# A change to a kernel

A Trainium2 kernel in Tile. Each change is traced through the code before it is run; then its result is given, and at the end why.

## The inputs

From the reference program:

~~~python
D_MODEL = 1024
BATCH = 1
SEQ = 512
DEPTH = 1
DEC_BATCH = 8
DEC_SEQ = 1
PAST_LEN = 4096
PAGE_SIZE = 128
GM_WIDTH = D_MODEL
GM_GROUPS = 4
GM_GROUP_DIM = GM_WIDTH // GM_GROUPS
GM_CHUNK = 128
RET_HEADS = 4
RET_DK = D_MODEL // RET_HEADS
RET_DV = 2 * RET_DK
RET_QK = RET_HEADS * RET_DK
RET_V = RET_HEADS * RET_DV
RET_CHUNK = 128
ROPE_BASE = 10000.0
D_FF = 4 * D_MODEL
EPS = 1e-6
IN_WIDTH = 2 * GM_WIDTH + 2 * RET_QK + 2 * RET_V + 2 * D_MODEL
SPLITS = [GM_WIDTH, 2 * GM_WIDTH, 2 * GM_WIDTH + RET_QK, 2 * GM_WIDTH + 2 * RET_QK,
          2 * GM_WIDTH + 2 * RET_QK + RET_V, 2 * GM_WIDTH + 2 * RET_QK + 2 * RET_V]
kernel_name = "hybrid_gmlp_retention_decoder_step"
_first_inputs = setup_inputs
_narrow_inputs = setup_inputs
~~~

The reference program's inputs, by name, type and shape:

~~~text
x_prompt: float32 [1, 512, 1024]
x_sample: float32 [8, 1, 1024]
state_ret: float32 [1, 8, 4, 256, 512]
norm_mix_g: float32 [1, 1024]
w_in: float32 [1, 1024, 10240]
b_gate: float32 [1, 2048]
gm_ln_g: float32 [1, 1024]
gm_ln_b: float32 [1, 1024]
gm_w_s: float32 [1, 4, 128, 128]
gm_b_s: float32 [1, 4, 128]
w_proj_gm: float32 [1, 1024, 1024]
w_proj_ret: float32 [1, 2048, 1024]
w_out: float32 [1, 1024, 1024]
norm_ffn_g: float32 [1, 1024]
w_up: float32 [1, 1024, 4096]
w_down: float32 [1, 4096, 1024]
norm_final_g: float32 [1024]
~~~

## The kernel

This version passes the check below. Parts that the changes do not touch are left out, as marked.

~~~python
from contextlib import ExitStack
import numpy as np
import concourse.bass as bass
import concourse.tile as tile
from concourse import mybir
from concourse._compat import with_exitstack
F32 = mybir.dt.float32
R = mybir.dt.float32r
AF = mybir.ActivationFunctionType
ALU = mybir.AluOpType
PSUM = bass.MemoryType.PSUM
DRAM = bass.MemoryType.DRAM
P = 128
DM = 1024
SEQ = 512
NS = 8
HC = 260
NH = 4
DK = 256
DV = 512
FF = 4096
EPS = 1e-6
PAST = 4096
N_WARM = 22
LA = 4
PRODS = ("1", "2", "4", "6", "5", "7", "3")
STEPS = ((4, 1, 1, 1), (2, 2, 2, 1), (2, 2, 3, 0))
WHERE = {"1": (0, 0), "2": (4, 0), "4": (4, 128), "7": ("s", 0), "5": ("s", 1), "6": ("s", 2), "3": ("s", 3)}
OPERAND = {"5": 0, "1": 1, "2": 2, "3": 3, "7": 4, "6": 5, "4": 6}
NC = 8
GAPS = ((7, 7, 1, 12, 9), (7, 4, 5, 3, 4), (7, 3, 3, 5, 11), (8, 5, 14, 4, 7))
U0, V0, Q0, K0, VR0, GR0, GA0, GB0 = 0, 1024, 2048, 3072, 4096, 6144, 8192, 9216
def f32(ap):
    return ap.bitcast(F32)
def ffn_order():
    for b, qs in ((0, "15"), (1, "1"), (0, "23647"), (1, PRODS[1:])):
        for q in qs:
            yield "u", b, q
    for c in range(1, NC):
        for i in range(2):
            b = 2 * c + i
            p, d = [("u", b, q) for q in PRODS], [("d", c - 1, 4 * i + n) for n in range(4)]
            for n, k in enumerate(STEPS[0 if b == 2 else 2 if b == 2 * NC - 1 else 1]):
                yield from p[:k]
                del p[:k]
                yield d[n]
    for m in range(8):
        yield "d", NC - 1, m
def ccols(c):
    return c // 2, (c % 2) * 128
@with_exitstack
def trunk_kernel(ctx: ExitStack, tc: tile.TileContext, t: dict, o: dict):
    nc = tc.nc
    V, S, PE, G = nc.vector, nc.scalar, nc.tensor, nc.gpsimd
    gam = [1.0 - 2.0 ** (-5.0 - h) for h in range(NH)]
    base = ctx.enter_context(tc.tile_pool(name="base", bufs=1))
    ps_mm = ctx.enter_context(tc.tile_pool(name="ps_mm", bufs=2, space=PSUM))
    psx = ExitStack()
    ps_s = psx.enter_context(tc.tile_pool(name="ps_s", bufs=1, space=PSUM))
    ps_x = psx.enter_context(tc.tile_pool(name="ps_x", bufs=2, space=PSUM))
    dram = ctx.enter_context(tc.tile_pool(name="dram", bufs=1, space=DRAM))
    h1_d = dram.tile([8, P, 2 * HC], F32, name="h1_d")
    gb_d = dram.tile([8, P, 2 * HC], F32, name="gb_d")
    row_d = [dram.tile([NS, 1024], F32, name=f"row_d{h}") for h in range(NH)]
    w_in = t["w_in"][0]
    tasks, done = [], set()
    def advance(T):
        try:
            w = next(T[0])
            T[1] = 1 if w is None else w
            return True
        except StopIteration:
            return False
    def spawn(g, now=True):
        T = [g, 1]
        if not now or advance(T):
            tasks.append(T)
    def micro():
        for T in list(tasks):
            if isinstance(T[1], int):
                T[1] -= 1
                if T[1] > 0:
                    continue
            elif not T[1]():
                continue
            if not advance(T):
                tasks.remove(T)
    def has(*keys):
        return lambda: all(k in done for k in keys)
    def until(*keys):
        n = 0
        while not has(*keys)():
            micro()
            n += 1
            assert n < 2000, [k for k in keys if k not in done]
    blocks, halves, sums_of = [], [], set()
    def add_block(src, uses):
        blocks.append(src)
        halves.extend((len(blocks) - 1, k0, c0, label) for label, k0, c0 in uses)
    def add_run(w, c, n, label, i0=0):
        for i in range(0, n, 2):
            add_block(w[:, c + 128 * i:c + 128 * (i + 2)],
                      [(f"{label}{i0 + i + j}", 4 * kh, 128 * j) for j in range(2) for kh in range(2)])
    def add_pb(h):
        for i in range(2):
            add_block(t["w_proj_ret"][0][DV * h:DV * (h + 1), 512 * i:512 * (i + 1)],
                      [(f"pb{h}_{4 * i + j}", 0, 128 * j) for j in range(4)])
    def build_stream():
        add_block(w_in[:, V0:V0 + 256], [(f"v{j}", 4 * kh, 128 * j) for kh in range(2) for j in range(2)])
        add_run(w_in, V0 + 256, 6, "v", 2)
        add_run(w_in, U0, 8, "u")
# ... lines 112 to 126 left out
        for kind, b, q in ffn_order():
            if kind == "u":
                if (kind, b) not in where:
                    where[kind, b] = len(blocks)
                    sums_of.add(len(blocks))
                    blocks.append(t["w_up"][0][:, 256 * b:256 * (b + 1)])
                halves.append((where[kind, b], *WHERE[q], f"up{b}_{q}"))
            else:
                if (kind, b, q // 4) not in where:
                    where[kind, b, q // 4] = len(blocks)
                    blocks.append(t["w_down"][0][512 * b:512 * (b + 1), 512 * (q // 4):512 * (q // 4 + 1)])
                halves.append((where[kind, b, q // 4], 0, 128 * (q % 4), f"dn{b}_{q}"))
    build_stream()
    raw_t, wt, sum_t = {}, {}, {}
    reads = [len({"s1", "s2", "s3", "s4"}) if b in sums_of else 0 for b in range(len(blocks))]
    for b, k0, _, _ in halves:
        reads[b] += k0 != "s"
    st = {"blk": 0, "split": 0, "use": 0, "sums": 0, "wpool": lambda i: (base, LA + 1)}
    def load_to(b, need=0):
        while st["blk"] <= min(b, len(blocks) - 1):
            i = st["blk"]
            src = blocks[i]
            if i >= 3 and reads[i - 3]:
                assert i > need, i
                return
            raw = base.tile([P, src.shape[0] // P, src.shape[1]], F32, tag="raw", bufs=3, name="raw")
            src = src.rearrange("(k p) c -> p k c", p=P)
            raw_t[i] = raw
            st["blk"] += 1
            if i == 0:
                return raw, src
            nc.sync.dma_start(out=raw, in_=src)
    def sums(b):
        while st["sums"]:
            yield
        st["sums"] = 4
        raw = raw_t[b]
        q11, q12, q21, q22 = (raw[:, k:k + 4, c:c + 128] for c in (0, 128) for k in (0, 4))
        z = sum_t[b] = st["spool"].tile([P, 4, 4, 128], F32, tag="sums", name="sums")
# ... lines 166 to 171 left out
    def split(i):
        b, k0, c0, _ = halves[i]
        load_to(b + (2 if i and halves[i - 1][0] == b else 1), b)
        if b in sums_of and b not in sum_t:
            sum_t[b] = None
            spawn(sums(b), now=False)
        pool, bufs = st["wpool"](i)
        wh = pool.tile([P, 4, 128], R, tag="wh", bufs=bufs, name="wh")
        wl = pool.tile([P, 4, 128], R, tag="wl", bufs=bufs, name="wl")
        if k0 == "s":
            yield has(("sum", b, c0))
            src = sum_t[b][:, c0]
        else:
            src = raw_t[b][:, k0:k0 + 4, c0:c0 + 128]
        S.activation(out=wh, in_=src, func=AF.Copy)
        yield
        V.tensor_tensor(out=wl, in0=src, in1=f32(wh), op=ALU.subtract)
        reads[b] -= k0 != "s"
        st["sums"] -= k0 == "s"
        wt[i] = (wh, wl)
    def split_to(n):
        while st["split"] <= min(n, len(halves) - 1):
            spawn(split(st["split"]))
            st["split"] += 1
    def take(label):
        i = st["use"]
        assert halves[i][3] == label, (halves[i], label)
        split_to(i + LA)
        while i not in wt:
            micro()
        st["use"] += 1
        return wt.pop(i)
    def prod(ps, w2, j, k, x2, hhs, first, last):
        (wh, wl), (xh_, xl_) = w2, x2
        for q, (w, x) in enumerate(((wh, xh_), (wh, xl_), (wl, xh_))):
            for hh in hhs:
                PE.matmul(ps[:, hh, :HC], lhsT=w[:, j, :], rhs=x[:, k, hh, :],
                          start=(first and q == 0), stop=(last and q == 2))
    def half(ps, label, x2, k0, first, last, need=None):
        w2 = take(label)
        for j in range(4):
            micro()
            if need is not None:
                until((need, k0 + j))
            prod(ps, w2, j, k0 + j, x2, (0, 1), first and j == 0, last and j == 3)
    def mm_tile():
        return ps_mm.tile([P, 2, 512], F32, tag="mm", name="mm")
    def x_tile():
        return ps_x.tile([P, 4, 128], F32, tag="x", name="xps")
    def item(label, x2, need=None, ps=None):
        ps = mm_tile() if ps is None else ps
        half(ps, label, x2, 0, True, False, need)
        half(ps, label, x2, 4, False, True, need)
        return ps
    def tmp():
        return base.tile([P, 2, HC], F32, tag="tmp", bufs=4, name="tmp")
    def tmp4():
        r = base.tile([P, 2 * HC], F32, tag="m4", bufs=2, name="tmp4")
        return r[:, :512].rearrange("p (a b) -> p a b", a=4)
    def hilo(oh, ol, src):
        S.activation(out=oh, in_=src, func=AF.Copy)
        yield
        V.tensor_tensor(out=ol, in0=src, in1=f32(oh), op=ALU.subtract)
    def flat(z):
        return z.rearrange("p h c -> p (h c)")
    def hs8(z):
        return z.rearrange("p (h s) -> p h s", h=2)
    def halves_of(pt):
        return pt.rearrange("p (h a) b -> p h (a b)", h=2)
    gm = ExitStack()
    xp = ExitStack()
    xpool = xp.enter_context(tc.tile_pool(name="xpool", bufs=1, side="right"))
    gpool = gm.enter_context(tc.tile_pool(name="gpool", bufs=1))
    ident = base.tile([P, P], F32, name="ident")
    xT = gpool.tile([P, 8, 2, HC], F32, tag="gu", name="xT")
    vec = base.tile([P, 40], F32, name="vec")
    raw0, src0 = load_to(0)
    def x_in(a, b):
        nc.sync.dma_start(out=xT[:, a:b], in_=t["xT"][:, a:b])
    def w_in0(a, b):
        nc.sync.dma_start(out=raw0[:, a:b], in_=src0[:, a:b])
# ... lines 253 to 263 left out
    g_mix, g_ffn, b_gate, g_fin = vec[:, 0:8], vec[:, 8:16], vec[:, 16:32], vec[:, 32:40]
    ones = base.tile([P, P], F32, name="ones")
    V.memset(ones, 1.0)
    warm = ones.bitcast(mybir.dt.bfloat16)
    neghalf = base.tile([P, 8], F32, name="neghalf")
    G.memset(neghalf, -0.5)
    S.activation(out=neghalf, in_=neghalf, func=AF.Copy)
    ps_w = ps_s.tile([P, 2, 512], F32, tag="st", name="ps_w")
    for i in range(N_WARM):
        PE.matmul(ps_w[:, i % 2, :256], lhsT=warm[:, :P], rhs=warm, start=True, stop=True)
    xh = xpool.tile([P, 8, 2, HC], R, name="xh")
    xl = xpool.tile([P, 8, 2, HC], R, name="xl")
    X = (xh, xl)
    fw = [(base.tile([P, 4, 128], R, tag="wh", bufs=LA + 1, name="wh"),
           base.tile([P, 4, 128], R, tag="wl", bufs=LA + 1, name="wl")) for _ in range(4)]
    st["split"] = st["use"] = 4
    reads[0] = 0
    def first_split(k0, n):
        for j in range(2):
            wh, wl = fw[2 * (k0 // 4) + j]
            ks = slice(k0 % 4, k0 % 4 + n)
            src = raw0[:, k0:k0 + n, 128 * j:128 * (j + 1)]
            S.activation(out=wh[:, ks], in_=src, func=AF.Copy)
            V.tensor_tensor(out=wl[:, ks], in0=src, in1=f32(wh[:, ks]), op=ALU.subtract)
# ... lines 288 to 290 left out
        S.activation(out=xh[:, k], in_=xT[:, k], func=AF.Copy, scale=g_mix[:, k:k + 1])
        V.scalar_tensor_tensor(out=xl[:, k], in0=xT[:, k], scalar=g_mix[:, k:k + 1], in1=f32(xh[:, k]),
                               op0=ALU.mult, op1=ALU.subtract)
        if k == 0:
            first_split(0, 2)
    cbig = base.tile([P, 544], F32, name="cbig")
# ... lines 297 to 301 left out
    sel = base.tile([P, 8], R, name="sel")
    cosr = xpool.tile([P, 2, HC], F32, name="cosr")
    sinr = xpool.tile([P, 2, HC], F32, name="sinr")
    nc.scalar.dma_start(out=cosr, in_=t["c_cos"])
    nc.scalar.dma_start(out=sinr, in_=t["c_sin"])
    def rsqrt_mean(dst, src, scale, n=P):
        V.tensor_scalar(out=dst, in0=src, scalar1=scale, scalar2=EPS, op0=ALU.mult, op1=ALU.add)
        G.tensor_tensor(out=dst, in0=dst, in1=neghalf[:n, :dst.shape[-1]], op=ALU.pow)
    def bcast_rows(rs, out, lag, banks):
        dg = base.tile([P, 2 * HC], F32, tag="m4", bufs=2, name="dg")
# ... lines 312 to 314 left out
        V.tensor_scalar(out=dg[:NS, 512:520], in0=ident[:NS, :NS], scalar1=rs[:NS, 4:5], scalar2=None, op0=ALU.mult)
        yield lag
        pa, pb = banks()
        PE.matmul(pa, lhsT=ones, rhs=dg[:, :512], start=True, stop=True)
        PE.matmul(pb[:, :8], lhsT=ones[:NS, :], rhs=dg[:NS, 512:520], start=True, stop=True)
        yield 2
        V.tensor_copy(out=out[:, :, 0:256], in_=pa.rearrange("p (h a) -> p h a", h=2))
        V.tensor_copy(out=out[:, :, 256:HC], in_=hs8(pb[:, :8]))
    rb = base.tile([P, 2, HC], F32, tag="rb", name="rb")
    def x_banks():
        return [x_tile().rearrange("p a b -> p (a b)") for _ in range(2)]
    rst = base.tile([P, 5], F32, name="rst")
    def token_rsqrt(pool, sq, key, lag, banks):
        rs = rst
        sqs = pool.tile([P, 8], F32, name="sqs")
        V.memset(rs, 1.0)
        V.tensor_copy(out=hs8(sqs), in_=sq[:, :, 256:HC])
        yield lag[0]
        pt, _ = banks()
        for c in range(4):
            hh, off = ccols(c)
            PE.matmul(pt[:, c:c + 1], lhsT=sq[:, hh, off:off + 128], rhs=ones[:, 0:1], start=True, stop=True)
        PE.matmul(pt[:NS, 4:5], lhsT=sqs, rhs=ones[:, 0:1], start=True, stop=True)
        yield
        V.tensor_copy(out=rs[:, 0:4], in_=pt[:, 0:4])
        V.tensor_copy(out=rs[:NS, 4:5], in_=pt[:NS, 4:5])
        rsqrt_mean(rs, rs, 1.0 / DM)
        yield lag[1]
        yield from bcast_rows(rs, rb, lag[2], banks)
        done.add(key)
    def x_norm():
        sq = gpool.tile([P, 2, HC], F32, tag="sw", name="xsq")
# ... lines 347 to 354 left out
        V.tensor_tensor(out=cosr, in0=cosr, in1=rb, op=ALU.mult)
        V.tensor_tensor(out=sinr, in0=sinr, in1=rb, op=ALU.mult)
        S.activation(out=sel, in_=cbig[:, 536:544], func=AF.Copy)
        V.tensor_tensor(out=kd, in0=kd, in1=rst[:, 0:4].unsqueeze(1).to_broadcast([P, NH, 4]), op=ALU.mult)
    def scaled(ps):
        z = tmp()
        V.tensor_tensor(out=z, in0=ps[:, :, :HC], in1=rb, op=ALU.mult)
        return z
    smpv = gpool.tile([P, 8, 8], F32, name="smpv")
    lng = gpool.tile([P, DM], F32, name="lng")
    lnb = gpool.tile([P, DM], F32, name="lnb")
    bsb = gpool.tile([P, 4, 128], F32, name="bsb")
    w00 = gpool.tile([P, 4], F32, name="w00")
    ws2 = gpool.tile([P, 4, 2, 128], R, name="ws2")
    GM = {}
    def ws_prep():
# ... lines 371 to 376 left out
        wsn = flat(gpool.tile([P, 2, HC], F32, tag="sw", name="wsn"))[:, :512].rearrange("p (g i) -> p g i", g=4)
# ... lines 378 to 385 left out
    def v_task(m, ps):
        if m < 2:
            z = gpool.tile([P, 2, 2, HC], F32, tag="xg", bufs=2, name="vraw")[:, 0]
            S.copy(out=z, in_=ps[:, :, :HC])
        yield has("rb")
        if m == 0:
            GM["vtok"] = gpool.tile([P, 4, DM], F32, tag="vtok", name="vtok")
# ... lines 393 to 397 left out
        S.activation(out=z, in_=z, func=AF.Gelu_apprx_tanh)
        yield 3
        V.tensor_copy(out=hs8(smpv[:, m, :]), in_=z[:, :, 256:HC])
        pt = x_tile()
# ... lines 402 to 407 left out
    spawn(x_norm(), now=False)
# ... lines 409 to 411 left out
        for m, ps in ((0, ps0), (1, ps1)):
# ... lines 413 to 417 left out
    spawn(ws_prep(), now=False)
    for m in range(2, 8):
        ps = item(f"v{m}", X, ps=ps_s.tile([P, 2, 512], F32, tag="st", name="ps_v2") if m == 2 else None)
        spawn(v_task(m, ps))
    vnh = gpool.tile([P, 4, DM], R, name="vnh")
    vnl = gpool.tile([P, 4, DM], R, name="vnl")
    gu = gpool.tile([P, 8, 2, HC], F32, tag="gu", name="gu")
    al = gpool.tile([P, 8, 2, HC], R, name="al")
    mixs = gpool.tile([P, 8, 8], F32, name="mixs")
    mv = gpool.tile([P, 5, 2], F32, name="mv")
    gvs = gpool.tile([NS, DM], F32, tag="vs", name="gvs")
    def ln(src, c, n):
        junk = gpool.tile([P, 2, 2, HC], F32, tag="xg", bufs=2, name="junkl").rearrange("p a h c -> p (a h c)")[:n, :DM]
        mu, rs = mv[:n, c, 0:1], mv[:n, c, 1:2]
        S.activation(out=junk, in_=src, func=AF.Copy, accum_out=mu)
        yield
        V.tensor_scalar(out=mu, in0=mu, scalar1=-1.0 / DM, scalar2=None, op0=ALU.mult)
        yield
        S.activation(out=junk, in_=src, func=AF.Square, bias=mu, accum_out=rs)
        V.scalar_tensor_tensor(out=src, in0=src, scalar=mu, in1=lng[:n], op0=ALU.add, op1=ALU.mult)
# ... lines 438 to 440 left out
        V.scalar_tensor_tensor(out=src, in0=src, scalar=rs, in1=lnb[:n], op0=ALU.mult, op1=ALU.add)
# ... lines 442 to 448 left out
        pt = x_tile()
# ... lines 450 to 476 left out
    def gating_all():
        yield has("ws", "mixs", *[("vn", c) for c in range(4)])
        yield
        GM["ah"] = gpool.tile([P, 8, 2, HC], R, tag="vtok", name="ah")
        for ct in range(8):
# ... lines 482 to 484 left out
            pw = ps_s.tile([P, 2, 512], F32, tag="st", name="ps_g") if ct % 2 else None
# ... lines 486 to 505 left out
    def gate_evac(ct, g, m4):
        V.tensor_tensor(out=m4, in0=m4, in1=bsb[:, g, :].unsqueeze(1).to_broadcast([P, 4, 128]), op=ALU.add)
        a = gu[:, ct]
        V.tensor_tensor(out=a[:, :, 256:HC], in0=a[:, :, 256:HC], in1=hs8(mixs[:, ct, :]), op=ALU.mult)
        V.tensor_tensor(out=a[:, :, 0:256], in0=a[:, :, 0:256], in1=halves_of(m4), op=ALU.mult)
        yield 8
        yield from hilo(GM["ah"][:, ct], al[:, ct], a)
        done.add(("a", ct))
    def u_task(m, ps):
        z = scaled(ps)
        yield 4
        S.activation(out=gu[:, m], in_=z, func=AF.Gelu_apprx_tanh)
        done.add(("u", m))
    spawn(ln_all(), now=False)
    spawn(gating_all(), now=False)
    for m in range(8):
        spawn(u_task(m, item(f"u{m}", X)))
    def ga_task(m, ps):
        if m % 2 == 0:
            GM["gaz"] = gpool.tile([P, 2, 2, HC], F32, tag="xg", bufs=2, name="gaz")
        z = GM["gaz"][:, m % 2]
        V.tensor_tensor(out=z, in0=ps[:, :, :HC], in1=rb, op=ALU.mult)
        GM["ga", m] = z
        yield 8
        S.activation(out=z, in_=z, func=AF.Sigmoid, bias=b_gate[:, m:m + 1])
        done.add(("ga", m))
    def pa_task(m, ps):
        z = GM["ga", m]
        yield has(("ga", m))
        V.tensor_tensor(out=z, in0=z, in1=ps[:, :, :HC], op=ALU.mult)
        G.dma_start(out=h1_d[m], in_=flat(z))
# ... lines 537 to 546 left out
    late = ctx.enter_context(tc.tile_pool(name="late", bufs=1))
    acc = late.tile([P, 8, 2, HC], F32, tag="acc", name="pbacc")
    hs = ExitStack()
    hp = hs.enter_context(tc.tile_pool(name="hp", bufs=1))
    state = t["state_ret"][0]
    rT = {}
    def rot():
        return hp.tile([P, 2, HC], F32, tag="rot", bufs=4, name="rot")
    def pb_items(h):
        until(("rs", h), *[("r", h, e) for e in range(4)])
        for m in range(8):
            ps = mm_tile()
            half(ps, f"pb{h}_{m}", rT[h], 0, True, True)
            yield m, ps
        done.add(("pb", h))
    class Head:
        pass
    def rope_first(ps):
        a, b = rot(), rot()
        V.tensor_tensor(out=a, in0=ps[:, :, :HC], in1=cosr, op=ALU.mult)
        V.tensor_tensor(out=b, in0=ps[:, :, :HC], in1=sinr, op=ALU.mult)
        return a, b
    def rope_second(ps, a, b):
        c, d = rot(), rot()
        V.tensor_tensor(out=c, in0=ps[:, :, :HC], in1=sinr, op=ALU.mult)
        V.tensor_tensor(out=d, in0=ps[:, :, :HC], in1=cosr, op=ALU.mult)
        V.tensor_tensor(out=a, in0=a, in1=c, op=ALU.subtract)
        V.tensor_tensor(out=b, in0=b, in1=d, op=ALU.add)
    def make_head(h):
        H = Head()
        g = gam[h]
        H.smp = hp.tile([P, 8, 8], F32, tag="smp", bufs=2, name="smp")
        H.ot = {}
        H.sp = {}
        def samp_cols(j, z):
            V.tensor_copy(out=hs8(H.smp[:, j, :]), in_=z[:, :, 256:HC])
        def k_task(ps, a, b):
            rope_second(ps, a, b)
            yield has(("step", h - 1, 3)) if h else 1
            H.kh = hp.tile([P, 2, 2, HC], R, tag="vkh", name="kh")
            H.kl = hp.tile([P, 2, 2, HC], R, tag="vkl", name="kl")
            H.kth = hp.tile([P, 4, DK], R, tag="kth", name="kth")
            H.ktl = hp.tile([P, 4, DK], R, tag="ktl", name="ktl")
# ... lines 590 to 606 left out
        def q_task(ps, a, b):
            rope_second(ps, a, b)
            yield
            H.q = hp.tile([P, 2, 4, 2, 128], R, tag="q", name="q")
# ... lines 611 to 637 left out
            H.sh = hp.tile([P, 4, 128], R, tag="sh", name="sh")
            H.sl = hp.tile([P, 4, 128], R, tag="sl", name="sl")
            yield from hilo(H.sh, H.sl, m4)
            done.add(("s", h))
        def v_task(e, ps):
# ... lines 643 to 648 left out
            if e == 0:
                H.vh = hp.tile([P, 4, DV], R, tag="vkh", name="vh")
                H.vl = hp.tile([P, 4, DV], R, tag="vkl", name="vl")
# ... lines 652 to 659 left out
        def o_norm(c, po):
            ss = hp.tile([P, 1], F32, tag="ss", bufs=2, name="ss")
            ob = hp.tile([P, DV], F32, tag="ob", bufs=4, name="ob")
# ... lines 663 to 673 left out
        def steps():
            yield has(("kt", h), ("s", h), *[("vt", h, e) for e in range(4)])
            yield 2
            st_ps = ps_s.tile([P, 2, DV], F32, tag="st", name="st_ps")
            Sh = Sl = None
            for c in range(4):
# ... lines 680 to 697 left out
                if c < 3:
                    Sh = hp.tile([P, 2, DV], R, tag="Sh", name="Sh")
                    Sl = hp.tile([P, 2, DV], R, tag="Sl", name="Sl")
# ... lines 701 to 707 left out
                else:
                    dec = float(g ** 511)
                    for d in range(2):
                        fin = base.tile([P, 2 * HC], F32, tag="m4", bufs=2, name="fin")
# ... lines 712 to 714 left out
        def gr_task(e, ps):
# ... lines 716 to 720 left out
            if e == 0:
                H.sgs = hp.tile([P, 4, 2, 4], F32, tag="sgs", bufs=2, name="sgs")
# ... lines 723 to 726 left out
            if h not in rT:
                rT[h] = (hp.tile([P, 4, 2, HC], R, tag="rh", name="rh"),
                         hp.tile([P, 4, 2, HC], R, tag="rl", name="rl"))
# ... lines 730 to 741 left out
        def sp_load(i):
            if i < 16:
                H.sp[i] = hp.tile([P, DV], F32, tag="sp", bufs=4, name="sp")
                nc.sync.dma_start(out=H.sp[i], in_=sview[:, :, i, :])
        def samples():
            yield has(*([("rs", h - 1)] if h else []), *[("vs", h, e) for e in range(4)])
            yield 3
            for j in range(2):
# ... lines 750 to 754 left out
                srow = hp.tile([NS, 512], F32, tag="os", bufs=2, name="srow")
# ... lines 756 to 761 left out
            qp = hp.tile([P, 16], F32, tag="qp", bufs=2, name="qp")
            kp = hp.tile([P, 16], F32, tag="kp", bufs=2, name="kp")
            vp = hp.tile([P, DV], F32, tag="vp", name="vp")
            so = hp.tile([P, DV], F32, tag="so", name="so")
# ... lines 766 to 784 left out
            soh, sol = (hp.tile([P, DV], R, tag=tag, bufs=n, name="so2") for tag, n in (("vp", 1), ("sp", 4)))
            yield from hilo(soh, sol, so)
            yield 7
            po = x_tile().rearrange("p a b -> p (a b)")
            PE.matmul(po[:NS, :], lhsT=sel, rhs=soh, start=True, stop=False)
            PE.matmul(po[:NS, :], lhsT=sel, rhs=sol, start=False, stop=True)
            yield
            ss = hp.tile([P, 1], F32, tag="ss", bufs=2, name="ss_s")
            os_ = hp.tile([NS, DV], F32, tag="os", bufs=2, name="os_")
            S.activation(out=os_, in_=po[:NS], func=AF.Square, accum_out=ss[:NS])
            S.copy(out=os_, in_=po[:NS])
            yield 3
            rsqrt_mean(ss[:NS], ss[:NS], 1.0 / DV, NS)
            yield 2
            S.activation(out=os_, in_=os_, func=AF.Copy, scale=ss[:NS])
            yield has(*[("r", h, e) for e in range(4)])
            yield
            rh, rl = rT[h]
            pt = x_tile()
            pv = pt[:, 0, :32].rearrange("p (e s) -> p e s", e=4)
            for e in range(4):
                PE.transpose(pv[:, e, :], os_[:, 128 * e:128 * (e + 1)], ident[:NS, :NS])
            yield
            rs = tmp4()[:, 0, :32].rearrange("p (e s) -> p e s", e=4)
            for hh in range(2):
                z = rs[:, :, 4 * hh:4 * hh + 4]
                V.tensor_tensor(out=z, in0=pv[:, :, 4 * hh:4 * hh + 4], in1=H.sgs[:, :, hh], op=ALU.mult)
            yield
            for hh in range(2):
                yield from hilo(rh[:, :, hh, 256:HC], rl[:, :, hh, 256:HC], rs[:, :, 4 * hh:4 * hh + 4])
            done.add(("rs", h))
        H.k_task, H.q_task, H.v_task, H.gr_task = k_task, q_task, v_task, gr_task
        H.steps, H.samples = steps, samples
        return H
    def acc_task(h, m, ps):
        if h == 1:
            S.copy(out=acc[:, m], in_=ps[:, :, :HC])
        else:
            V.tensor_tensor(out=acc[:, m], in0=acc[:, m], in1=ps[:, :, :HC], op=ALU.add)
    for h in range(NH):
        H = make_head(h)
        st["gap"] = GAPS[h][0]
        a, b = rope_first(item(f"k{h}_0", X))
        spawn(H.k_task(item(f"k{h}_1", X), a, b))
        spawn(H.samples(), now=False)
        spawn(H.steps(), now=False)
        a, b = rope_first(item(f"q{h}_0", X))
        spawn(H.q_task(item(f"q{h}_1", X), a, b))
# ... lines 833 to 836 left out
        for e in range(4):
            if h and e == 2:
                st["gap"] = GAPS[h][3]
                for m, ps in pb_items(h - 1):
# ... lines 841 to 844 left out
    def gb_task(m, ps):
        z = scaled(ps)
        b = rot()
        nc.sync.dma_start(out=flat(b), in_=h1_d[m])
        yield 6
        S.activation(out=z, in_=z, func=AF.Sigmoid, bias=b_gate[:, 8 + m:9 + m])
        yield 7
        G.dma_start(out=gb_d[m], in_=flat(z))
        V.tensor_tensor(out=acc[:, m], in0=acc[:, m], in1=z, op=ALU.mult)
        yield 8
        V.tensor_tensor(out=acc[:, m], in0=acc[:, m], in1=b, op=ALU.add)
        done.add(("gb", m))
    for m in range(8):
        spawn(gb_task(m, item(f"gb{m}", X)))
    until(*[("gb", m) for m in range(8)])
    xp.close()
    f0s = ExitStack()
    f0 = f0s.enter_context(tc.tile_pool(name="f0", bufs=1, side="right"))
    h2 = (f0.tile([P, 8, 2, HC], R, name="hh_t"), f0.tile([P, 8, 2, HC], R, name="hl_t"))
    lds = {}
    def ld(pool, tag, i):
        a = pool.tile([P, 2, HC], F32, tag=tag, bufs=4, name="ld")
        if i < 8:
            nc.sync.dma_start(out=flat(a), in_=gb_d[i])
        else:
            nc.sync.dma_start(out=a, in_=t["xT"][:, i - 8])
        lds[i] = a
    def h_task(m, ps):
        z = lds.pop(m)
        V.tensor_tensor(out=z, in0=z, in1=ps[:, :, :HC], op=ALU.mult)
        V.tensor_tensor(out=z, in0=z, in1=acc[:, m], op=ALU.add)
        yield 9
        yield from hilo(h2[0][:, m], h2[1][:, m], z)
        done.add(("h", m))
    for i in range(3):
        ld(hp, "rot", i)
    for m, ps in pb_items(NH - 1):
        spawn(h_task(m, ps))
        if m < 5:
            ld(hp, "rot", m + 3)
    until(("h", 7))
    hs.close()
    fsm = ctx.enter_context(tc.tile_pool(name="fsm", bufs=1))
    st["spool"] = fsm
    gps = ExitStack()
    gp = gps.enter_context(tc.tile_pool(name="gp", bufs=1))
    f0b = f0s.enter_context(tc.tile_pool(name="f0b", bufs=1, side="right"))
    XS = (gp.tile([P, 4, 7, HC], R, name="xsh"), gp.tile([P, 4, 7, HC], R, name="xsl"))
    x1 = late.tile([P, 8, 2, HC], F32, tag="acc", name="x1")
    sq = fsm.tile([P, 2, HC], F32, name="sq")
    qa = {}
    def wo_task(m, ps):
        V.tensor_tensor(out=x1[:, m], in0=lds.pop(8 + m), in1=ps[:, :, :HC], op=ALU.add)
        yield
        k = m % 4
        if m < 4:
            q = qa[m] = f0b.tile([P, 3, HC], F32, tag="qa", bufs=4, name="qa")
            b1, b2, ops, key = q[:, 1], q[:, 2], slice(0, 2), "xa"
        else:
            q = f0b.tile([P, 5, HC], F32, tag="qb", bufs=1, name="qb")
            b1, b2, ops, key = q[:, 0], q[:, 1], slice(4, 7), "xc"
        S.activation(out=q[:, 1:3] if m < 4 else q[:, 0:2], in_=x1[:, m], func=AF.Copy, scale=g_ffn[:, m:m + 1])
        if m >= 4:
            yield from hilo(XS[0][:, k, 2:4], XS[1][:, k, 2:4], q[:, 0:2])
            done.add(("xb", k))
        z = sq if m == 0 else tmp()
        S.activation(out=z, in_=x1[:, m], func=AF.Square)
        if m < 4:
            yield
            V.tensor_tensor(out=q[:, 0], in0=b1, in1=b2, op=ALU.subtract)
        else:
            a = qa.pop(k)
            V.tensor_tensor(out=q[:, 2], in0=b2, in1=a[:, 2], op=ALU.subtract)
            V.scalar_tensor_tensor(out=q[:, 3], in0=a[:, 0], scalar=-1.0, in1=b2, op0=ALU.mult, op1=ALU.subtract)
            V.tensor_tensor(out=q[:, 4], in0=b1, in1=q[:, 3], op=ALU.add)
        yield
        yield from hilo(XS[0][:, k, ops], XS[1][:, k, ops], q[:, 0:2] if m < 4 else q[:, 2:5])
        done.add((key, k))
        yield
        if m:
            V.tensor_tensor(out=sq, in0=sq, in1=z, op=ALU.add)
        done.add(("sq", m))
    for i in range(8, 11):
        ld(f0b, "ld", i)
    for m in range(8):
        spawn(wo_task(m, item(f"wo{m}", h2, "h")))
        if m < 5:
            ld(f0b, "ld", m + 11)
    psx.close()
    ps_u = ctx.enter_context(tc.tile_pool(name="ps_u", bufs=1, space=PSUM))
    def bank(tag):
        return ps_u.tile([P, 512], F32, tag=tag, name=f"b{tag}")
    def mm_banks():
        z = mm_tile()
        return z[:, 0], z[:, 1]
    def ffn_norm():
        yield has(*[("sq", m) for m in range(8)])
        yield
        yield from token_rsqrt(fsm, sq, "rb2", (3, 3, 2), mm_banks)
        f0s.close()
        F["pool"] = ctx.enter_context(tc.tile_pool(name="f1", bufs=1, side="right"))
        fin_setup(F["pool"])
        done.add("f1")
    F, U = {}, {}
    def snap(b, key, src):
        yield
        z = U[b, key] = fsm.tile([P, HC], F32, tag="snap", bufs=4, name="snap")
        S.copy(out=z, in_=src)
        done.add(("snap", b, key))
    def up_task(b):
        y1, y2 = tmp(), tmp()
        yield has(("u", b, "2"), ("snap", b, "1"))
        V.tensor_tensor(out=y1[:, 0], in0=U.pop((b, "1")), in1=U[b, "C"][:, :HC], op=ALU.add)
        yield has(("u", b, "4"), ("snap", b, "7"), ("snap", b, "5"))
        u3 = U.pop((b, "7"))
        V.scalar_tensor_tensor(out=y2[:, 1], in0=u3, scalar=-1.0, in1=U.pop((b, "5")), op0=ALU.mult, op1=ALU.subtract)
        V.tensor_tensor(out=y2[:, 0], in0=U[b, "D"][:, :HC], in1=u3, op=ALU.subtract)
        if b % 2 == 0:
            yield has("f1")
            F["a", b // 2] = [F["pool"].tile([P, 4, 2, HC], R, tag=n, bufs=2, name=n) for n in ("ah2", "al2")]
        spawn(act_task(b, 1, y2))
        yield has(("u", b, "3"), ("snap", b, "6"))
        V.tensor_tensor(out=y1[:, 1], in0=U.pop((b, "6")), in1=U[b, "B"][:, :HC], op=ALU.add)
        spawn(act_task(b, 0, y1))
    def act_task(b, i, y):
        yield has("rb2")
        V.scalar_tensor_tensor(out=y, in0=y, scalar=0.0, in1=rb, op0=ALU.max, op1=ALU.mult)
        yield 2
        S.activation(out=y, in_=y, func=AF.Square)
        yield 2
        f = 2 * (b % 2) + i
        ah, al = F["a", b // 2]
        yield from hilo(ah[:, f], al[:, f], y)
        done.add(("a2", b // 2, f))
    def up_product(b, q):
        tag = {"1": "A", "6": "A", "7": "A", "5": "B", "3": "B", "2": "C", "4": "D"}[q]
        first = q in "1524"
        if q == "1":
            spawn(up_task(b), now=False)
            if b == 1:
                z = mm_tile()
                U[b, "A"], U[b, "B"] = z[:, 0], z[:, 1]
        if first and (b, tag) not in U:
            if q == "1" and b:
                until(("snap", b - 1, "7"))
            U[b, tag] = bank(tag)
        ps, op = U[b, tag][:, :HC], OPERAND[q]
        wh, wl = take(f"up{b}_{q}")
        for k in range(4):
            if k % 2 == 0:
                micro()
            until(("xa" if op < 2 else "xb" if op < 4 else "xc", k))
            xh_, xl_ = XS[0][:, k, op], XS[1][:, k, op]
            for n, (w, x) in enumerate(((wh, xh_), (wh, xl_), (wl, xh_))):
                PE.matmul(ps, lhsT=w[:, k, :], rhs=x, start=(first and k + n == 0), stop=(k == 3 and n == 2),
                          skip_group_check=True)
        done.add(("u", b, q))
        if q in "1657":
            spawn(snap(b, q, ps))
    def down_task(m, ps):
        yield
        V.tensor_tensor(out=x1[:, m], in0=x1[:, m], in1=ps[:, :, :HC], op=ALU.add)
    def fin_setup(pool):
        F["sq"] = pool.tile([P, 2, HC], F32, name="fin_sq")
        F["z"] = pool.tile([P, 2, HC], F32, name="fin_z")
        F["rs"] = pool.tile([P, 2, 3], F32, name="rs3")
    def fin_task(m, ps, hh):
        x = x1[:, m, hh]
        V.tensor_tensor(out=x, in0=x, in1=ps, op=ALU.add)
        yield
        z = F["sq"][:, hh] if m == 0 else F["z"][:, hh] if m == 7 else tmp()[:, 0]
        S.activation(out=z, in_=x, func=AF.Square)
        if 0 < m < 7:
            yield
            V.tensor_tensor(out=F["sq"][:, hh], in0=F["sq"][:, hh], in1=z, op=ALU.add)
        done.add(("fin", m, hh))
    cols = (slice(0, 128), slice(128, 256), slice(HC - 128, HC))
    def fin_norm(hh):
        yield has(*[("fin", m, hh) for m in range(7)])
        if hh:
            yield has("sums0")
        za, zb = mm_tile(), mm_tile()
        pts = [za[:, 0, 0:1], za[:, 1, 0:1], zb[:, 0, 0:1]]
        for pt, c in zip(pts, cols):
            PE.matmul(pt, lhsT=F["sq"][:, hh, c], rhs=ones[:, 0:1], start=True, stop=False)
        yield has(("fin", 7, hh))
        if hh == 0:
            yield 2
        for pt, c in zip(pts, cols):
            PE.matmul(pt, lhsT=F["z"][:, hh, c], rhs=ones[:, 0:1], start=False, stop=True)
        if hh == 0:
            yield
        rs = F["rs"][:, hh, :]
        for q, pt in enumerate(pts):
            V.tensor_scalar(out=rs[:, q:q + 1], in0=pt, scalar1=1.0 / DM, scalar2=EPS, op0=ALU.mult, op1=ALU.add)
        done.add(f"sums{hh}")
        G.tensor_tensor(out=rs, in0=rs, in1=neghalf[:, :3], op=ALU.pow)
        if hh == 0:
            yield 2
        dg = base.tile([P, 2 * HC], F32, tag="m4", bufs=2, name="dg2")[:, :HC]
        for q, n in enumerate((128, 128, 4)):
            V.tensor_scalar(out=dg[:, 128 * q:128 * q + n], in0=ident[:, 128 - n:], scalar1=rs[:, q:q + 1],
                            scalar2=None, op0=ALU.mult)
        if hh == 0:
            yield 3
        pb = zb[:, 1, :HC]
        PE.matmul(pb, lhsT=ones, rhs=dg, start=True, stop=True)
        if hh == 0:
            yield
        for m in range(8):
            y = x1[:, m, hh]
            V.scalar_tensor_tensor(out=y, in0=y, scalar=g_fin[:, m:m + 1], in1=pb, op0=ALU.mult, op1=ALU.mult)
            if m % 2:
                q = nc.sync if m % 4 == 1 else nc.scalar
                q.dma_start(out=o["yT"][:, m - 1:m + 1, hh], in_=x1[:, m - 1:m + 1, hh])
                if hh == 0:
                    yield
    spawn(ffn_norm(), now=False)
    n_last = len(halves) - 8
    for kind, c, q in ffn_order():
        if kind == "u":
            up_product(c, q)
        elif c < NC - 1:
            until(*[("a2", c, k) for k in range(4)])
            ps = mm_tile()
            half(ps, f"dn{c}_{q}", F["a", c], 0, True, True)
            spawn(down_task(q, ps))
    gps.close()
    wp = ctx.enter_context(tc.tile_pool(name="wp", bufs=1))
    st["wpool"] = lambda i: (base, LA + 1) if i < n_last + 4 else (wp, 4)
    spawn(fin_norm(0), now=False)
    spawn(fin_norm(1), now=False)
    ww = {}
    for hh in range(2):
        for m in range(8):
            ps = bank("ABCD"[m % 4])[:, :HC]
            if hh == 0:
                ww[m] = take(f"dn{NC - 1}_{m}")
            wh, wl = ww[m]
            ah, al = F["a", NC - 1]
            for i, k in enumerate((0, 1, 3, 2)):
                if k % 2 == 0:
                    micro()
                until(("a2", NC - 1, k))
                for n, (w, x) in enumerate(((wh, ah), (wh, al), (wl, ah))):
                    PE.matmul(ps, lhsT=w[:, k, :], rhs=x[:, k, hh, :], start=(i + n == 0), stop=(i == 3 and n == 2))
            spawn(fin_task(m, ps, hh))
    while tasks:
        micro()
def constants():
    a = np.arange(DK // 2, dtype=np.float32) * (np.float32(1) / np.float32(DK // 2 - 1))
# ... lines 1096 to 1110 left out
    for s in range(NS):
        tab[16 * s:16 * (s + 1), 536 + s] = 1.0
    return {"c_ident": np.eye(P, dtype=np.float32), "c_tab": tab.astype(np.float32),
            "c_cos": np.cos(ang).astype(np.float32), "c_sin": np.sin(ang).astype(np.float32)}
_INS = ["x_prompt", "x_sample", "state_ret", "norm_mix_g", "w_in", "b_gate", "gm_ln_g", "gm_ln_b", "gm_w_s", "gm_b_s",
        "w_proj_gm", "w_proj_ret", "w_out", "norm_ffn_g", "w_up", "w_down", "norm_final_g"]
_OUTS = [("yT", (P, 8, 2, HC)), ("new_p", (1, 1, NH, DK, DV)), ("new_s", (1, NS, NH, DK, DV)),
         ("gm_v", (1, NS, 1, DM))]
def layout(inputs):
    a = {n: np.ascontiguousarray(inputs[n]) for n in _INS}
    x, xs = a["x_prompt"][0], a["x_sample"][:, 0]
    cols = np.concatenate([x[:256], xs[:4], x[256:], xs[4:]], axis=0)
    a["xT"] = np.ascontiguousarray(cols.reshape(2, HC, 8, P).transpose(3, 2, 0, 1))
    vecs = np.concatenate([a["norm_mix_g"][0], a["norm_ffn_g"][0], a["b_gate"][0], a["norm_final_g"]]).reshape(40, P)
    a["vecs"] = np.ascontiguousarray(vecs.T)
    a["wsT"] = np.ascontiguousarray(a["gm_w_s"][0].transpose(2, 0, 1))
    a.update(constants())
    return a
def _build(arrays):
    import concourse.bacc as bacc
    nc = bacc.Bacc("TRN2", target_bir_lowering=False, num_devices=1)
    t = {}
    for name, a in arrays.items():
        t[name] = nc.dram_tensor(f"in_{name}", a.shape, mybir.dt.from_np(a.dtype), kind="ExternalInput").ap()
    o = {name: nc.dram_tensor(f"out_{name}", shape, F32, kind="ExternalOutput").ap() for name, shape in _OUTS}
    with tile.TileContext(nc) as tc:
        with tc.manual_schedule():
            trunk_kernel(tc, t, o)
    return nc
def kernel(**inputs):
    from concourse.bass_utils import run_bass_kernel_spmd
    arrays = layout(inputs)
    nc = _build(arrays)
    r = run_bass_kernel_spmd(nc, [{f"in_{n}": a for n, a in arrays.items()}], core_ids=[0])
    out = {n: r.results[0][f"out_{n}"] for n, _ in _OUTS}
    rows = np.ascontiguousarray(out["yT"].transpose(2, 3, 1, 0)).reshape(2, HC, DM)
    y_p, y_s = (np.ascontiguousarray(z) for z in (rows[:, :256], rows[:, 256:]))
    return (y_p.reshape(1, SEQ, DM), y_s.reshape(NS, 1, DM), out["new_p"], out["new_s"], out["gm_v"])
~~~

## The check

Each version is built for the chip and then run in the instruction-level simulator with its race detector on. The run must end, and the outputs must be finite and agree with the reference within bounds. A version can fail by a data race, a semaphore race, a deadlock, NaN or inf, wrong values, a read of memory that it has not written, or a refusal by the build. The simulator fills memory that was never written with NaN and refuses most reads of bytes that still belong to an earlier tile. Tile gives a tile its slot at its first write; tiles of one tag take their slots in the order in which the code first writes them, while other ready work may be reordered; a deadlock over slots is found when the kernel is built. The race detector takes semaphore waits and drains, with what follows from them, as order. Queue order serves between TensorE's matmuls and transposes, except in the row-tile case below; on another engine it does not order a compute instruction's write after an earlier compute instruction's read, whatever the distance. It also counts as data races, when nothing orders them, two engines on one PSUM bank and 32-partition quadrant, reads included; two matmuls from different row tiles of one tiling mode into one bank and quadrant; and two Pool instructions in which different Q7 cores both read or both write the same 16 partitions, the cores being counted from each operand's start partition. A wait on an engine's compute instruction covers its earlier compute instructions. Most reads of SBUF or PSUM bytes last written under another tensor's name are refused, padding included.

## Change 1, to the kernel above

~~~diff
--- before.py
+++ after.py
@@ -25,17 +25,19 @@
 LA = 4
 PRODS = ("1", "2", "4", "6", "5", "7", "3")
 STEPS = ((4, 1, 1, 1), (2, 2, 2, 1), (2, 2, 3, 0))
-WHERE = {"1": (0, 0), "2": (4, 0), "4": (4, 128), "7": ("s", 0), "5": ("s", 1), "6": ("s", 2), "3": ("s", 3)}
-OPERAND = {"5": 0, "1": 1, "2": 2, "3": 3, "7": 4, "6": 5, "4": 6}
+PLAIN = (("a", 0, 0), ("b", 0, 128), ("c", 4, 0), ("d", 4, 128))
+WHERE = {**{q: (k, c) for q, k, c in PLAIN}, "1": (0, 0), "2": (4, 0), "4": (4, 128), "7": ("s", 0), "5": ("s", 1), "6": ("s", 2), "3": ("s", 3)}
+OPERAND = {"1": 0, "2": 2, "3": 3, "5": 4, "7": 5, "6": 6, "4": 7}
 NC = 8
 GAPS = ((7, 7, 1, 12, 9), (7, 4, 5, 3, 4), (7, 3, 3, 5, 11), (8, 5, 14, 4, 7))
 U0, V0, Q0, K0, VR0, GR0, GA0, GB0 = 0, 1024, 2048, 3072, 4096, 6144, 8192, 9216
 def f32(ap):
     return ap.bitcast(F32)
 def ffn_order():
-    for b, qs in ((0, "15"), (1, "1"), (0, "23647"), (1, PRODS[1:])):
-        for q in qs:
-            yield "u", b, q
+    for q in "abcd":
+        yield "u", 0, q
+    for q in PRODS:
+        yield "u", 1, q
     for c in range(1, NC):
         for i in range(2):
             b = 2 * c + i
@@ -128,7 +130,8 @@
             if kind == "u":
                 if (kind, b) not in where:
                     where[kind, b] = len(blocks)
-                    sums_of.add(len(blocks))
+                    if b:
+                        sums_of.add(len(blocks))
                     blocks.append(t["w_up"][0][:, 256 * b:256 * (b + 1)])
                 halves.append((where[kind, b], *WHERE[q], f"up{b}_{q}"))
             else:
@@ -889,41 +892,44 @@
     gps = ExitStack()
     gp = gps.enter_context(tc.tile_pool(name="gp", bufs=1))
     f0b = f0s.enter_context(tc.tile_pool(name="f0b", bufs=1, side="right"))
-    XS = (gp.tile([P, 4, 7, HC], R, name="xsh"), gp.tile([P, 4, 7, HC], R, name="xsl"))
+    XS = (gp.tile([P, 4, 8, HC], R, name="xsh"), gp.tile([P, 4, 8, HC], R, name="xsl"))
     x1 = late.tile([P, 8, 2, HC], F32, tag="acc", name="x1")
     sq = fsm.tile([P, 2, HC], F32, name="sq")
-    qa = {}
     def wo_task(m, ps):
         V.tensor_tensor(out=x1[:, m], in0=lds.pop(8 + m), in1=ps[:, :, :HC], op=ALU.add)
         yield
-        k = m % 4
-        if m < 4:
-            q = qa[m] = f0b.tile([P, 3, HC], F32, tag="qa", bufs=4, name="qa")
-            b1, b2, ops, key = q[:, 1], q[:, 2], slice(0, 2), "xa"
-        else:
-            q = f0b.tile([P, 5, HC], F32, tag="qb", bufs=1, name="qb")
-            b1, b2, ops, key = q[:, 0], q[:, 1], slice(4, 7), "xc"
-        S.activation(out=q[:, 1:3] if m < 4 else q[:, 0:2], in_=x1[:, m], func=AF.Copy, scale=g_ffn[:, m:m + 1])
-        if m >= 4:
-            yield from hilo(XS[0][:, k, 2:4], XS[1][:, k, 2:4], q[:, 0:2])
-            done.add(("xb", k))
+        xh_, xl_ = (z[:, m % 4, 2 * (m // 4):2 * (m // 4) + 2] for z in XS)
+        S.activation(out=xh_, in_=x1[:, m], func=AF.Copy, scale=g_ffn[:, m:m + 1])
         z = sq if m == 0 else tmp()
         S.activation(out=z, in_=x1[:, m], func=AF.Square)
-        if m < 4:
-            yield
-            V.tensor_tensor(out=q[:, 0], in0=b1, in1=b2, op=ALU.subtract)
-        else:
-            a = qa.pop(k)
-            V.tensor_tensor(out=q[:, 2], in0=b2, in1=a[:, 2], op=ALU.subtract)
-            V.scalar_tensor_tensor(out=q[:, 3], in0=a[:, 0], scalar=-1.0, in1=b2, op0=ALU.mult, op1=ALU.subtract)
-            V.tensor_tensor(out=q[:, 4], in0=b1, in1=q[:, 3], op=ALU.add)
-        yield
-        yield from hilo(XS[0][:, k, ops], XS[1][:, k, ops], q[:, 0:2] if m < 4 else q[:, 2:5])
-        done.add((key, k))
+        yield
+        V.scalar_tensor_tensor(out=xl_, in0=x1[:, m], scalar=g_ffn[:, m:m + 1], in1=f32(xh_), op0=ALU.mult,
+                               op1=ALU.subtract)
+        done.add(("g", m))
         yield
         if m:
             V.tensor_tensor(out=sq, in0=sq, in1=z, op=ALU.add)
         done.add(("sq", m))
+    def xs_sums():
+        for k in range(4):
+            yield has(("sq", k + 4))
+            yield 2
+            q = fsm.tile([P, 4, HC], F32, tag="xq", name="xq")
+            r = fsm.tile([P, 4, HC], F32, tag="xr", name="xr")
+            for i in range(2):
+                m = k + 4 * i
+                S.activation(out=q[:, 2 * i:2 * i + 2], in_=x1[:, m], func=AF.Copy, scale=g_ffn[:, m:m + 1])
+            yield 2
+            V.tensor_tensor(out=r[:, 0:2], in0=q[:, 0:4:3], in1=q[:, 1:2].to_broadcast([P, 2, HC]), op=ALU.subtract)
+            V.scalar_tensor_tensor(out=r[:, 2], in0=r[:, 0], scalar=-1.0, in1=q[:, 3], op0=ALU.mult, op1=ALU.subtract)
+            yield
+            V.tensor_tensor(out=r[:, 3], in0=q[:, 2], in1=r[:, 2], op=ALU.add)
+            yield
+            S.activation(out=XS[0][:, k, 4:8], in_=r, func=AF.Copy)
+            yield 2
+            V.tensor_tensor(out=XS[1][:, k, 4:8], in0=r, in1=f32(XS[0][:, k, 4:8]), op=ALU.subtract)
+            done.add(("xs", k))
+    spawn(xs_sums(), now=False)
     for i in range(8, 11):
         ld(f0b, "ld", i)
     for m in range(8):
@@ -934,13 +940,12 @@
     ps_u = ctx.enter_context(tc.tile_pool(name="ps_u", bufs=1, space=PSUM))
     def bank(tag):
         return ps_u.tile([P, 512], F32, tag=tag, name=f"b{tag}")
-    def mm_banks():
-        z = mm_tile()
-        return z[:, 0], z[:, 1]
+    def norm_banks():
+        return bank("C"), bank("D")
     def ffn_norm():
         yield has(*[("sq", m) for m in range(8)])
         yield
-        yield from token_rsqrt(fsm, sq, "rb2", (3, 3, 2), mm_banks)
+        yield from token_rsqrt(fsm, sq, "rb2", (3, 3, 2), norm_banks)
         f0s.close()
         F["pool"] = ctx.enter_context(tc.tile_pool(name="f1", bufs=1, side="right"))
         fin_setup(F["pool"])
@@ -962,13 +967,13 @@
         if b % 2 == 0:
             yield has("f1")
             F["a", b // 2] = [F["pool"].tile([P, 4, 2, HC], R, tag=n, bufs=2, name=n) for n in ("ah2", "al2")]
-        spawn(act_task(b, 1, y2))
+        spawn(act_task(b, 1, y2, y2))
         yield has(("u", b, "3"), ("snap", b, "6"))
         V.tensor_tensor(out=y1[:, 1], in0=U.pop((b, "6")), in1=U[b, "B"][:, :HC], op=ALU.add)
-        spawn(act_task(b, 0, y1))
-    def act_task(b, i, y):
+        spawn(act_task(b, 0, y1, y1))
+    def act_task(b, i, x, y):
         yield has("rb2")
-        V.scalar_tensor_tensor(out=y, in0=y, scalar=0.0, in1=rb, op0=ALU.max, op1=ALU.mult)
+        V.scalar_tensor_tensor(out=y, in0=x, scalar=0.0, in1=rb, op0=ALU.max, op1=ALU.mult)
         yield 2
         S.activation(out=y, in_=y, func=AF.Square)
         yield 2
@@ -976,16 +981,32 @@
         ah, al = F["a", b // 2]
         yield from hilo(ah[:, f], al[:, f], y)
         done.add(("a2", b // 2, f))
+    def up_plain(q):
+        i, kh = "abcd".index(q) % 2, "abcd".index(q) // 2
+        if kh == 0:
+            U["plain", i] = mm_tile()
+        ps, w2 = U["plain", i], take(f"up0_{q}")
+        for j in range(4):
+            micro()
+            until(("g", 4 * kh + j))
+            for n, (w, x) in enumerate(((w2[0], XS[0]), (w2[0], XS[1]), (w2[1], XS[0]))):
+                for hh in range(2):
+                    PE.matmul(ps[:, hh, :HC], lhsT=w[:, j, :], rhs=x[:, j, 2 * kh + hh], start=(kh + j + n == 0),
+                              stop=(kh == 1 and j == 3 and n == 2))
+        if kh == 1:
+            spawn(plain_task(i, ps), now=False)
+    def plain_task(i, ps):
+        yield has("f1")
+        if i == 0:
+            F["a", 0] = [F["pool"].tile([P, 4, 2, HC], R, tag=n, bufs=2, name=n) for n in ("ah2", "al2")]
+        yield from act_task(0, i, ps[:, :, :HC], tmp())
     def up_product(b, q):
         tag = {"1": "A", "6": "A", "7": "A", "5": "B", "3": "B", "2": "C", "4": "D"}[q]
         first = q in "1524"
         if q == "1":
             spawn(up_task(b), now=False)
-            if b == 1:
-                z = mm_tile()
-                U[b, "A"], U[b, "B"] = z[:, 0], z[:, 1]
-        if first and (b, tag) not in U:
-            if q == "1" and b:
+        if first:
+            if q == "1" and b > 1:
                 until(("snap", b - 1, "7"))
             U[b, tag] = bank(tag)
         ps, op = U[b, tag][:, :HC], OPERAND[q]
@@ -993,7 +1014,8 @@
         for k in range(4):
             if k % 2 == 0:
                 micro()
-            until(("xa" if op < 2 else "xb" if op < 4 else "xc", k))
+            if op > 3:
+                until(("xs", k))
             xh_, xl_ = XS[0][:, k, op], XS[1][:, k, op]
             for n, (w, x) in enumerate(((wh, xh_), (wh, xl_), (wl, xh_))):
                 PE.matmul(ps, lhsT=w[:, k, :], rhs=x, start=(first and k + n == 0), stop=(k == 3 and n == 2),
@@ -1024,22 +1046,27 @@
         if hh:
             yield has("sums0")
         za, zb = mm_tile(), mm_tile()
-        pts = [za[:, 0, 0:1], za[:, 1, 0:1], zb[:, 0, 0:1]]
+        pts = (za[:, 0, 0:1], za[:, 1, 0:1], zb[:, 0, 0:1])
         for pt, c in zip(pts, cols):
             PE.matmul(pt, lhsT=F["sq"][:, hh, c], rhs=ones[:, 0:1], start=True, stop=False)
         yield has(("fin", 7, hh))
-        if hh == 0:
+        if hh:
+            fin_pair(*rest.pop(0))
+        else:
             yield 2
         for pt, c in zip(pts, cols):
             PE.matmul(pt, lhsT=F["z"][:, hh, c], rhs=ones[:, 0:1], start=False, stop=True)
         if hh == 0:
             yield
         rs = F["rs"][:, hh, :]
-        for q, pt in enumerate(pts):
-            V.tensor_scalar(out=rs[:, q:q + 1], in0=pt, scalar1=1.0 / DM, scalar2=EPS, op0=ALU.mult, op1=ALU.add)
+        for a, b in ((rs[:, 0:2].unsqueeze(2), za[:, :, 0:1]), (rs[:, 2:3], pts[2])):
+            V.tensor_scalar(out=a, in0=b, scalar1=1.0 / DM, scalar2=EPS, op0=ALU.mult, op1=ALU.add)
         done.add(f"sums{hh}")
         G.tensor_tensor(out=rs, in0=rs, in1=neghalf[:, :3], op=ALU.pow)
-        if hh == 0:
+        if hh:
+            while rest:
+                fin_pair(*rest.pop(0))
+        else:
             yield 2
         dg = base.tile([P, 2 * HC], F32, tag="m4", bufs=2, name="dg2")[:, :HC]
         for q, n in enumerate((128, 128, 4)):
@@ -1051,19 +1078,23 @@
         PE.matmul(pb, lhsT=ones, rhs=dg, start=True, stop=True)
         if hh == 0:
             yield
-        for m in range(8):
-            y = x1[:, m, hh]
-            V.scalar_tensor_tensor(out=y, in0=y, scalar=g_fin[:, m:m + 1], in1=pb, op0=ALU.mult, op1=ALU.mult)
-            if m % 2:
-                q = nc.sync if m % 4 == 1 else nc.scalar
-                q.dma_start(out=o["yT"][:, m - 1:m + 1, hh], in_=x1[:, m - 1:m + 1, hh])
-                if hh == 0:
-                    yield
+            rest.extend((hh, m, pb) for m in (2, 4, 6))
+        fin_pair(hh, 0, pb)
+        if hh:
+            for m in (2, 4, 6):
+                fin_pair(hh, m, pb)
+    rest = []
+    def fin_pair(hh, m, pb):
+        for i in (m, m + 1):
+            y = x1[:, i, hh]
+            V.scalar_tensor_tensor(out=y, in0=y, scalar=g_fin[:, i:i + 1], in1=pb, op0=ALU.mult, op1=ALU.mult)
+        q = nc.scalar if m % 4 else nc.sync
+        q.dma_start(out=o["yT"][:, m:m + 2, hh], in_=x1[:, m:m + 2, hh])
     spawn(ffn_norm(), now=False)
     n_last = len(halves) - 8
     for kind, c, q in ffn_order():
         if kind == "u":
-            up_product(c, q)
+            up_product(c, q) if c else up_plain(q)
         elif c < NC - 1:
             until(*[("a2", c, k) for k in range(4)])
             ps = mm_tile()
~~~

### Trace

1. Inventory of the hunks.
   - Tables: `PLAIN`, `WHERE` gains a–d, `OPERAND` is renumbered to 8 operand slots.
   - `ffn_order`: block 0 becomes four plain halves, then all of block 1.
   - `build_stream`: block up0 leaves `sums_of`.
   - `XS` grows from 7 to 8 slots; tags `qa`, `qb` go; `wo_task` writes slots 0–3; `xs_sums` writes 4–7 through tags `xq`, `xr` in `fsm`.
   - The norm's PSUM moves from tag `mm` to banks C and D.
   - `act_task` takes source and destination; `up_plain` and `plain_task` are new and use two `mm` tiles.
   - `up_product`: `mm` tile for b=1 gone, waits changed to `xs`.
   - `fin_norm`: merged `tensor_scalar`, a list `rest`, and `fin_pair` with output DMAs.

2. Are the operands the same numbers? Before: the operand of product 5 = b11−b12, 7 = b22−b12, 6 = −(b11−b12)−b22, 4 = b21 + that. Now `q[:, 0:2]` holds b11, b12 and `q[:, 2:4]` holds b21, b22. `q[:, 0:4:3]` picks indices 0 and 3, so r0 = b11−b12 and r1 = b22−b12; r2 = −r0−b22; r3 = b21+r2. They land in slots 4, 5, 6, 7, which `OPERAND` gives to 5, 7, 6, 4. Products 1, 2, 3 read slots 0, 2, 3 = b11, b21, b22. The algebra is unchanged.

3. Plain halves. `up_plain`: a→(i 0, kh 0), b→(1,0), c→(0,1), d→(1,1); PLAIN gives k0 0,0,4,4 and c0 0,128,0,128. The rhs is `x[:, j, 2 * kh + hh]`; `wo_task` wrote m=4kh+j there. `start` holds only at kh=j=n=0, once for each hh bank, and `stop` at the end. Each hh lies in its own bank, so no group clears another. Block up0 has `reads` = 4, brought to 0 by four splits. Sums for up1 start with the split of up1_1, when `st["spool"]` is already set.

4. Space. Left grows by XS 8320 B and xq+xr 8320 B = 16640 B. Right loses qa 12480 and qb 5200 = 17680 B while f0 is open; f1 (about 37.5 KB) is smaller than f0 plus the remaining f0b (41600 B). The peak does not grow.

5. Can norm tiles in banks C and D cross with up1's C and D? Count micros from the end of the wo loop: sq7 is done at micro 3, `ffn_norm` moves on at 3 and 4, the pt matmuls into C come at 7, the copies at 8, the pa/pb matmuls at 13 and the rb copies at 15. Part of `bcast_rows` is left out, but its printed yields give these numbers. The four `up_plain` calls run at least 16 micros, so up1_2 first writes C afterwards. Readers are emitted before the next writer. The unused second bank of the first pair is never written and takes no slot.

6. `plain_task` waits for f1 at micro 15; task 0 is earlier in the list and creates `F["a", 0]` before task 1 uses it. Its V read has one PSUM input (`ps`) and SBUF `rb`. Both `mm` tiles are read long before dn0_0 asks for one. `tmp` has 4 slots: two plain, y1 and y2 of b=1; the plain ones have all readers emitted before up_task(2) writes. This part closes.

7. `up_product` for b=1: snap of "1" is emitted in the first micro of product 2, before product 6 writes A again; snap 5 before product 3. The `until(("xs", k))` covers slots 4–7; slots 0–3 were written before the plain halves passed `("g", ...)`.

8. Final norm: which `mm` slots are alive? `ps_mm` has bufs=2. hh=0 runs `za, zb = mm_tile(), mm_tile()`; call them za0, zb0. They take both slots. The unchanged line `pb = zb[:, 1, :HC]` puts the broadcast of hh=0 in zb0. za0's last reader is the merged `tensor_scalar`, before `sums0`; the rest of zb0's life is decided by the readers of pb.

9. Who reads pb of hh=0? Now `fin_pair(0, 0, pb)` is emitted at once, and `rest.extend((hh, m, pb) for m in (2, 4, 6))` defers three pairs. Nothing pops `rest` except the hh=1 generator: `fin_pair(*rest.pop(0))` after `yield has(("fin", 7, hh))`, and `while rest` after the pow. Each pair's V instruction has `in1=pb`, so zb0 is accessed until `fin_pair(0, 6, pb)`.

10. When is zb1 first written? hh=1 passes `has("sums0")`, makes za1 and zb1, and runs three matmuls with `start=True` on `F["sq"]`: two into za1, the third into `zb[:, 0, 0:1]` of zb1. za1 gets za0's slot. zb1 needs the slot of zb0, as there is no third. This matmul is emitted before the `yield has(("fin", 7, hh))`, hence before any deferred pair.

11. Does another engine's progress free the slot? Follow the order on V: the hh=1 `V.tensor_scalar` on `(rs[:, 2:3], pts[2])` reads zb1; only after it come `fin_pair(0, 4)` and `fin_pair(0, 6)`. The Trainium skill's PSUM page says the VectorE queue is strict FIFO, and the kernel is traced inside `tc.manual_schedule()`, which keeps each engine's instructions in the order written. So: the matmul on zb1 waits for the release of zb0; the release waits for `fin_pair(0, 6)`; that stands behind the V read of zb1; that read waits for the matmul. The cycle is closed.

12. Could the first popped pair be enough, or timing avoid it? No: pairs 4 and 6 are always after the read. Even pair 2 stands behind `fin_task(7, 1)`'s add, whose product matmuls are emitted on TensorE after the blocked matmul whenever `fin 0..6` is seen before them. The code before the change emitted all eight pb readers within hh=0's own generator: 9 micros of yields (2+1+2+3+1) reach the first ones and three more finish them, while the hh=1 loop has about 16, so they preceded zb1's first write.

13. Remaining places: `rest` is non-empty at the pop (hh=0 reaches `extend` about 9 micros after fin 7,0). `za[:, :, 0:1]` is [P,2,1] against `unsqueeze(2)` [P,2,1], both columns written. Output pairs 0, 2, 4, 6 cover both halves once. None of these fails.

14. Weighing: the plain block, XS layout, norm banks and space all close. The one fault is the slot cycle on tag `mm`, which holds on every schedule because in this kernel, traced under `tc.manual_schedule()`, emission order fixes it. Slot deadlocks are found when the kernel is built, before any value is computed. The forecast is a deadlock over zb0's slot.

Verdict before the run: it deadlocks (chance of passing: 4 in 100).

### Result

The version deadlocked.

~~~text
DeadlockException: Deadlock detected!
Tile mm_13548 (needed by I-13551, InstMatmult from kernel.py::1051) is waiting for a slot of tag 'mm' (without tag= or offset=, a tile's tag is its name) of pool 'ps_mm' (bufs=2); all of that tag's slots are held by mm_13397, mm_13547.
If the tiles on a line above must be live at the same time, raise bufs= for their tag or give some of them another tag.
  line 1174, in kernel: nc = _build(arrays)
  line 1167, in _build: with tile.TileContext(nc) as tc:
~~~

## Trying a fix

Steps 9 to 11 found it: mm_13548 is zb1, needed by third-sum matmul I-13551; holders mm_13397 and mm_13547 are zb0 and za1. Deferral needs another home for zb1. Banks A and B have no later user once `fin` 0 to 6 of half 1 are done.

~~~diff
--- before.py
+++ after.py
@@ -1046,6 +1046,7 @@
         if hh:
             yield has("sums0")
-        za, zb = mm_tile(), mm_tile()
-        pts = (za[:, 0, 0:1], za[:, 1, 0:1], zb[:, 0, 0:1])
+        za, zb = mm_tile(), None if hh else mm_tile()
+        z2, z3 = (bank("A"), bank("B")) if hh else (zb[:, 0], zb[:, 1])
+        pts = (za[:, 0, 0:1], za[:, 1, 0:1], z2[:, 0:1])
         for pt, c in zip(pts, cols):
             PE.matmul(pt, lhsT=F["sq"][:, hh, c], rhs=ones[:, 0:1], start=True, stop=False)
@@ -1075,5 +1076,5 @@
         if hh == 0:
             yield 3
-        pb = zb[:, 1, :HC]
+        pb = z3[:, :HC]
         PE.matmul(pb, lhsT=ones, rhs=dg, start=True, stop=True)
         if hh == 0:
~~~

Half 1 now takes one `mm` slot, that of za0, whose readers precede `sums0`. Its third sum and broadcast reuse banks A and B; their last readers, the adds for m = 4 and 5, are already emitted, and m = 7 uses D. PSUM stays at eight banks and every group has its own bank. The remaining risk is a fault elsewhere in the large change, hidden because the build stopped here. Chance of passing: 87 in 100.

The patched version passed the check.

The run confirms that the patched version builds and passes the check; it was not run on a chip. The patch cures the fault for the check: in half 1 only za1 needs an `mm` slot. The deferred pairs and the merged `tensor_scalar` stay, and the code shows no other place to mend. Banks A and B bring no new wait on the adds of m = 4 and 5: half 1's third sum reads `F["sq"]`, which already depends on the adds of m = 0 to 6, and the broadcast depends on the sums. No hunk was tested alone.

## Why change 1 failed

The rule is Tile's slot rule: a tile takes its slot at its first write, as given under "The check", and that write waits for the last accesses of the tile whose slot it needs, so those accesses must not in turn wait for the write. The kernel is traced inside `tc.manual_schedule()`, so each engine issues its instructions in the order written, which keeps pairs 4 and 6 behind the read of zb1 that the code emits before them. Before the change, hh=0's own generator emitted all eight pb reads before zb1's first write.

On a chip. The build stops while the instructions are being ordered, so no program exists and nothing reaches a chip.

The trace in hindsight. The forecast was right, by the true cause; step 11 decided it, after steps 9 and 10 had placed the deferred readers and zb1's first write. Step 12 errs on pair 2: it has the product matmuls of `fin_task(7, 1)` "emitted on TensorE after the blocked matmul" if `fin 0..6` is seen first, and that does not happen. Counting micros of the hh=1 loop, `fin` 6 is done at the 16th and last; `fin_norm(1)` passes its first wait at the 17th and writes zb1 at the 18th. All product matmuls of m=7 are already emitted, so pair 2 is not held; pairs 4 and 6 close the cycle. Step 5 used printed yields around left-out lines of `bcast_rows`. That the other changed parts hold is supported by the patched version passing.

To carry over. When a change defers reads of a tile to a later generator, check whether that generator first writes a new tile of the same full tag before emitting them, and whether they then wait for that write, by their data or, as here, because a read of the new tile precedes them on the same engine, whose instructions `tc.manual_schedule()` keeps in the order written.
